# A change to a kernel

A Trainium2 kernel in Tile. Each change is traced through the code before it is run; then its result is given, and at the end why.

## The inputs

From the reference program:

~~~python
D_MODEL = 1024
BATCH = 1
SEQ = 1024
DEPTH = 2
DEC_BATCH = 8
DEC_SEQ = 1
PAST_LEN = 1024
PAGE_SIZE = 128
N_MIXERS = 2
N_A = (DEPTH + 1) // 2
N_B = DEPTH // 2
D_RNN = D_MODEL
LRU_BLOCKS = 4
LRU_BW = D_RNN // LRU_BLOCKS
LRU_C = 8.0
CONV_W = 4
N_HEADS = 16
N_KV = 4
GROUP = N_HEADS // N_KV
HEAD_DIM = 64
Q_DIM = N_HEADS * HEAD_DIM
KV_DIM = N_KV * HEAD_DIM
QKV_DIM = Q_DIM + 2 * KV_DIM
WINDOW = 128
BLOCK = WINDOW
D_FF = 4 * D_MODEL
RMS_EPS = 1e-6
NEG_INF = -1e30
kernel_name = "hybrid_rglru_swa_sink_decoder_step"
_drawn_inputs = setup_inputs
def setup_inputs(seed: int = 0) -> dict:
    key = jax.random.key(seed)
    ks = jax.random.split(key, 24)
    f32 = jnp.float32
    w_buf = min(WINDOW, PAST_LEN)
    def nrm(k, shape, scale):
        return jax.random.normal(k, shape, f32) * scale
    u = jax.random.uniform(ks[15], (N_A, D_RNN), f32, minval=0.9, maxval=0.999)
    a_base = u ** (1.0 / LRU_C)
    lam = jnp.log(a_base) - jnp.log1p(-a_base)
    return {
        "x_prompt": nrm(ks[0], (BATCH, SEQ, D_MODEL), 1.0),
        "x_sample": nrm(ks[1], (DEC_BATCH, DEC_SEQ, D_MODEL), 1.0),
        "state_rglru_h": nrm(ks[2], (N_A, DEC_BATCH, D_RNN), 0.5),
        "state_rglru_conv": nrm(ks[3], (N_A, DEC_BATCH, CONV_W - 1, D_RNN), 1.0),
        "cache_swa_k": nrm(ks[4], (N_B, DEC_BATCH, w_buf, N_KV, HEAD_DIM), 1.0),
        "cache_swa_v": nrm(ks[5], (N_B, DEC_BATCH, w_buf, N_KV, HEAD_DIM), 1.0),
        "norm_mix_g": 1.0 + nrm(ks[6], (DEPTH, D_MODEL), 0.02),
        "norm_mlp_g": 1.0 + nrm(ks[7], (DEPTH, D_MODEL), 0.02),
        "lru_w_in": nrm(ks[8], (N_A, D_MODEL, 2 * D_RNN), D_MODEL ** -0.5),
        "lru_conv_w": nrm(ks[9], (N_A, CONV_W, D_RNN), CONV_W ** -0.5),
        "lru_conv_b": nrm(ks[10], (N_A, D_RNN), 0.01),
        "lru_w_a": nrm(ks[11], (N_A, LRU_BLOCKS, LRU_BW, LRU_BW), LRU_BW ** -0.5),
        "lru_b_a": nrm(ks[12], (N_A, D_RNN), 0.01),
        "lru_w_x": nrm(ks[13], (N_A, LRU_BLOCKS, LRU_BW, LRU_BW), LRU_BW ** -0.5),
        "lru_b_x": nrm(ks[14], (N_A, D_RNN), 0.01),
        "lru_lambda": lam,
        "lru_w_out": nrm(ks[16], (N_A, D_RNN, D_MODEL), D_RNN ** -0.5),
        "attn_w_qkv": nrm(ks[17], (N_B, D_MODEL, QKV_DIM), D_MODEL ** -0.5),
        "attn_q_norm": 1.0 + nrm(ks[18], (N_B, HEAD_DIM), 0.02),
        "attn_k_norm": 1.0 + nrm(ks[19], (N_B, HEAD_DIM), 0.02),
        "attn_sinks": nrm(ks[20], (N_B, N_HEADS), 0.5),
        "attn_w_out": nrm(ks[21], (N_B, Q_DIM, D_MODEL), Q_DIM ** -0.5),
        "mlp_w_up": nrm(ks[22], (DEPTH, D_MODEL, D_FF), D_MODEL ** -0.5),
        "mlp_w_down": nrm(ks[23], (DEPTH, D_FF, D_MODEL), 0.7 * D_FF ** -0.5),
    }
def setup_inputs(seed=0):
    import zlib
    import numpy as np
    out = dict(_drawn_inputs(seed))
    spreads = {}
    factors = {'norm_mlp_g': 2.911,
     'lru_b_a': 25.613,
     'lru_b_x': 8.0,
     'attn_q_norm': 45.392,
     'attn_k_norm': 7.856,
     'attn_sinks': 200.0}
    for name, (base, spread) in spreads.items():
        noise = np.random.default_rng([zlib.crc32(name.encode()), seed]).standard_normal(out[name].shape)
        drawn = base * np.exp(spread * noise) if base else spread * noise
        out[name] = __import__('jax').numpy.asarray(drawn.astype(out[name].dtype))
    for name, factor in factors.items():
        out[name] = (out[name] * factor).astype(out[name].dtype)
    return out
~~~

## The kernel

This version passes the check below. Parts that the changes do not touch are left out, as marked.

~~~python
import math
from contextlib import ExitStack
import numpy as np
import concourse.bass as bass
import concourse.tile as tile
from concourse import mybir
from concourse._compat import with_exitstack
F32 = mybir.dt.float32
F32R = mybir.dt.float32r
AF = mybir.ActivationFunctionType
ALU = mybir.AluOpType
PSUM = bass.MemoryType.PSUM
P = 128
D = 1024
M8 = D // P
SEQ = 1024
NS = 8
T = SEQ + NS
CH = T // 3
NCH = 3
DFF = 4096
NB = SEQ // P
HALF = T // 2
NCK = 5
NSP = [14, 15]
CHUNKS = [[range(3 * c, min(3 * c + 3, 14)) for c in range(NCK)],
          [[14, 0, 1]] + [range(3 * c - 1, 3 * c + 2) for c in range(1, NCK)]]
KEPT = [None, 14]
RQ = 2 * P * 3
QT = T // 4
NPAIR = DFF // (2 * P)
EPS = 1e-6
MASKED = 256.0 * 1e30
SLOPES = [2.0 ** (-8.0 * (h + 1) / 16.0) for h in range(16)]
HEAD_PERM = [((2 * (t // 4) + u) * 4 + t % 4) for t in range(8) for u in range(2)]
VEC = {}
# ... lines 37 to 45 left out
NVEC = _off
C_DIST, C_ID, C_BLK = 0, 256, 384
NCONST = 512
LRU = [(s[0], int(s[1])) for s in (
    "c1 c0 x4 g0 c2 c3 r0 c4 x5 s0 g1 c5 r1 x7 x6 s1 g2 r2 s2 c7 o5 c6 o0 o1 o3 g3 r3 s3 o6 o2 o4 o7").split()]
@with_exitstack
def trunk(ctx: ExitStack, tc: tile.TileContext, I, O):
    nc = tc.nc
    pe, act, dve, pool, sp = nc.tensor, nc.scalar, nc.vector, nc.gpsimd, nc.sync
    cp = ctx.enter_context(tc.tile_pool(name="cp", bufs=1))
    ap = ctx.enter_context(tc.tile_pool(name="ap", bufs=33))
    wp = ctx.enter_context(tc.tile_pool(name="wp", bufs=12))
    rp = ctx.enter_context(tc.tile_pool(name="rp", bufs=2))
# ... lines 59 to 63 left out
    def swap_banks(name):
        open_banks.close()
        psum["pool"] = open_banks.enter_context(tc.tile_pool(name=name, bufs=8, space=PSUM, reuse_waits="tile"))
    swap_banks("p0")
    def swap_small(name, bufs):
        open_small.close()
        small["kind"] = name[0]
        small["pool"] = open_small.enter_context(tc.tile_pool(name=name, bufs=bufs, reuse_waits="tile"))
    swap_small("s0", 9)
    cnt = [0]
    def nm(s):
        cnt[0] += 1
        return f"{s}{cnt[0]}"
    def A(s="a"):
        return ap.tile([P, T], F32, tag="A", name=nm(s))
    def W(s="w"):
        return wp.tile([P, T], F32, tag="W", name=nm(s))
    def S(s="s"):
        return small["pool"].tile([P, CH], F32, tag="S", name=nm(s))
    BANKS = {"N": 1, "P": 3, "S": 2, "T": 1, "O": 1}
    ring = ["P", "P", "P", "S", "S", "T", "O"]
    turn = [0]
    def B(tag=None):
        if tag is None:
            tag = ring[turn[0] % len(ring)]
            turn[0] += 1
        return psum["pool"].tile([P, 512], F32, tag=tag, bufs=BANKS[tag], name=nm("b" + tag))
    def DB(tag):
        return psum["pool"].tile([P, 1024], F32, tag="D" + tag, bufs=2 if tag == "G" else 1, name=nm("bD"))
    def quarters(x):
        return x.rearrange("p (b c) -> p b c", b=2)
    def inner(d):
        return quarters(d)[:, :, 0:QT]
    def r_(x):
        return x.bitcast(F32R)
    def cs(c):
        return slice(c * CH, (c + 1) * CH)
    con = cp.tile([P, NCONST], F32, name="con")
    ones = cp.tile([P, P], F32, name="ones")
    pool.memset(ones, 1.0 / D)
    vec = cp.tile([P, NVEC], F32, name="vec")
    aux = cp.tile([P, CH], F32, name="aux")
# ... lines 106 to 109 left out
    def V(n, m=0):
        o, _ = VEC[n]
        return vec[:, o + m:o + m + 1]
    def VV(n):
        o, w = VEC[n]
        return vec[:, o:o + w]
    eps = V("eps")
    raws = []
    def fetch(n):
        while len(raws) < min(n, len(units)):
# ... lines 120 to 123 left out
            if not direct:
                raws.append(small["pool"].tile([P, RQ], F32, tag="Q", name=nm("raw")))
            elif name[:2] == "ds" and j >= 2:
                raws.append(A("raw"))
            else:
                raws.append(rp.tile([P, D], F32, tag="R", name=nm("raw")))
            with ExitStack() as s:
# ... lines 131 to 135 left out
                if j == 34 or name[:2] == "ds":
                    last[name] = ins
    def split_unit(raw, alloc, eng, parts=1):
        hi, lo = alloc("wh"), alloc("wl")
        for q in range(parts):
            sl = slice(q * D // parts, (q + 1) * D // parts)
            act.copy(r_(hi[:, sl]), raw[:, sl])
            eng.tensor_tensor(r_(lo[:, sl]), raw[:, sl], hi[:, sl], ALU.subtract)
        return hi, lo
    units = []
    loaded = {}
    def add_units(name, src, n, alloc=lambda j: W):
        for j in range(n):
            units.append((name, j, src[j], alloc(j)))
    for o in [("x", m) for m in range(4)] + LRU:
        if o[0] == "g":
            units.append(("gate", o[1], I["w_gate"][o[1]], W))
        elif o[0] in "xo":
            m = o[1] + (8 if o[0] == "x" else 0)
            units.append(("in", m, I["w_in"][m], W))
    add_units("wo0", I["w_out0"], 8, lambda j: W if j < 6 else A)
    for layer in range(2):
        add_units(f"up{layer}", I["w_up"][layer], 2 * NPAIR, lambda j: None)
        for b in range(4 * NCK):
            for j in range(2):
                units.append((f"dn{layer}", 2 * b + j, I[f"w_dn{layer}"][2 * b + j][:, 0:2 * P * len(CHUNKS[layer][b // 4])], None))
        add_units(f"ds{layer}", I[f"w_dn{layer}"][8 * NCK:], 2 * (NPAIR - NSP[layer]), lambda j: W)
        if layer == 0:
            for n, t in (("k", 0), ("q", 0), ("v", 0), ("v", 1), ("q", 1), ("q", 2), ("q", 3), ("k", 1),
                         ("q", 4), ("q", 5), ("q", 6), ("q", 7)):
                units.append((n, t, I["w_qkv"][{"q": 0, "k": 8, "v": 10}[n] + t], W))
            add_units("wo1", I["w_out1"], 8, lambda j: A if j in (2, 3) else W)
    index = {(n, j): k for k, (n, j, _, _) in enumerate(units)}
    nloaded = [0]
    def ensure(k):
        while nloaded[0] <= min(k, len(units) - 1):
            n, j, _, alloc = units[nloaded[0]]
            fetch(nloaded[0] + (4 if n[:2] == "dn" else 2))
            if alloc is None:
                loaded[(n, j)] = raws[nloaded[0]]
            else:
                loaded[(n, j)] = split_unit(raws[nloaded[0]], alloc, dve, 2 if nloaded[0] < 4 else 1)
            nloaded[0] += 1
    def unit(n, j, ahead=2):
        k = index[(n, j)]
        for _ in range(ahead):
            if k + 1 < len(units) and units[k + 1][3] is not None:
                k += 1
        ensure(k)
        return loaded.pop((n, j))
    def passes(w, x):
        (wh, wl), (xh, xl) = w, x
        return ((wh, xh), (wh, xl), (wl, xh))
    def mm_steps(outs, w, xs, chunks, col=lambda k: k * P, ks=None):
        nk = len(xs)
        for k in ks or range(nk):
            for a, (wt, xt) in enumerate(passes(w if isinstance(w, tuple) else w[k], xs[k])):
                for o, c in zip(outs, chunks):
                    last["mm"] = pe.matmul(o, lhsT=r_(wt[:, col(k):col(k) + P]), rhs=r_(xt[:, cs(c)]),
                                           start=(k == 0 and a == 0), stop=(k == nk - 1 and a == 2)).ins
            yield
    def run(steps):
        for _ in steps:
            pass
    def mm_group(*args, **kw):
        run(mm_steps(*args, **kw))
    def banks3(tag=None):
        return [B(tag)[:, :CH] for _ in range(NCH)]
    def proj(w, xs, **kw):
        for c in range(NCH):
            o = B()[:, :CH]
            mm_group([o], w, xs, [c], **kw)
            yield c, o
    last = {}
    def proj_many(ws, xs, evac):
        for c in range(NCH):
            for i, w in enumerate(ws):
                o = B()[:, :CH]
                mm_group([o], w, xs, [c])
                evac(i, c, o)
    def split_act_dve(hi, lo, src, sl, eng=dve):
        act.copy(r_(hi[:, sl]), src)
        eng.tensor_tensor(r_(lo[:, sl]), src, hi[:, sl], ALU.subtract)
    def block_sums(ps, s, w):
        hi, lo = S("shi"), S("slo")
        act.copy(r_(hi), s)
        dve.tensor_tensor(r_(lo), s, hi, ALU.subtract)
        pe.matmul(ps, lhsT=r_(w), rhs=r_(hi), start=True, stop=False)
        pe.matmul(ps, lhsT=r_(w), rhs=r_(lo), start=False, stop=True)
    class SumSq:
        def __init__(self, eng=dve):
            self.eng = eng
            self.parts = []
        def add(self, x, m):
            s = S("sq")
            act.activation(s, x, AF.Square)
            if m in (0, M8 - 1) or (m == M8 // 2 and self.eng is not dve):
                self.parts.append(s)
            else:
                eng = self.eng if m < M8 // 2 else dve
                eng.tensor_tensor(self.parts[-1], self.parts[-1], s, ALU.add)
        def total(self, ps):
            s = self.parts[0]
            for x in self.parts[1:]:
                dve.tensor_tensor(s, s, x, ALU.add)
            block_sums(ps, s, ones)
    def rstd_m2(ps, out=None):
        r0, q = S("r0"), S("q")
        act.activation(q, ps, AF.Ln, bias=eps)
        act.activation(r0, q, AF.Exp, scale=-0.5)
        last["rstd"] = act.activation(q, r0, AF.Square).ins
        dve.scalar_tensor_tensor(q, ps, eps, q, ALU.add, ALU.mult)
        out = r0 if out is None else out
        dve.scalar_tensor_tensor(out, q, -3.0, r0, ALU.add, ALU.mult)
        return out
    def token_factors(ssq, out=None):
        ps = B("N")[:, :CH]
        with tc.high_priority():
            ssq.total(ps)
            return rstd_m2(ps, out)
    def norm_chunk(ssq, xs, gname, hs, c, engs=(dve, dve)):
        r = token_factors(ssq)
        for m in range(M8):
            t = S("t")
            dve.scalar_tensor_tensor(t, xs[m][:, cs(c)], V(gname, m), r, ALU.mult, ALU.mult)
            split_act_dve(hs[m][0], hs[m][1], t, cs(c), engs[m % 2])
    def pin_tables():
        tc.keep_in_program_order(act.preload_act_table_set("natural_log_exp_and_others"))
    def down_steps(w, srcs, xs, gname, hs, before=None, after=None, col=lambda m, k: k * P, early=0):
        for c in range(NCH):
            ssq = SumSq() if gname else None
            held = []
            if c == 0 and early:
                held = banks3("P")
                for m in range(3):
                    before(m, -1)
                    yield from mm_steps([held[m]], w(m), srcs, [c], col=lambda k: col(m, k), ks=range(early))
            for m in range(M8):
                if before:
                    before(m, c)
                o, ks = (held[m], range(early, M8)) if m < len(held) else (B("P" if held and m == 3 else None)[:, :CH], None)
                yield from mm_steps([o], w(m), srcs, [c], col=lambda k: col(m, k), ks=ks)
                dve.tensor_tensor(xs[m][:, cs(c)], o, xs[m][:, cs(c)], ALU.add)
                if after:
                    after(m, c)
                if gname:
                    with tc.high_priority():
                        ssq.add(xs[m][:, cs(c)], m)
            if gname:
                norm_chunk(ssq, xs, gname, hs, c)
    def entry_steps(w, srcs, xs, gname, r, spill, before, after, early=0):
        stats = []
        for c in range(NCH):
            ssq = SumSq()
            held = []
            if c == 0 and early:
                held = banks3("P")
                for m in range(3):
                    before(m, -1)
                    yield from mm_steps([held[m]], w(m), srcs, [c], ks=range(early))
            for m in range(M8):
                if m == 4 and stats:
                    factors(stats.pop(), B("N"))
                before(m, c)
                o, ks = (held[m], range(early, M8)) if m < len(held) else (B("P" if held and m == 3 else None)[:, :CH], None)
                yield from mm_steps([o], w(m), srcs, [c], ks=ks)
                x, y = xs[m][:, cs(c)], S("y")
                dve.tensor_tensor(y, o, x, ALU.add)
                act.dma_start(spill[m][:, cs(c)], y)
                ssq.add(y, m)
                act.activation(x, y, AF.Copy, scale=V(gname, m))
                if c == NCH - 1:
# ... lines 308 to 310 left out
    def factors(stat, ps):
        ssq, out = stat
        ssq.total(ps[:, :CH])
        rstd_m2(ps[:, :CH], out)
    def out_proj(name, srcs, xsrc, gname, r, spill, **kw):
        xs, ws = [], []
        def need(n):
            while len(ws) < n:
                m = len(ws)
                ws.append(unit(name, m, 0))
                xs.append(A("x"))
                sp.dma_start(xs[m], xsrc[m])
        rs["tok"] = xs
        return xs, need, entry_steps(lambda m: ws[m], srcs, xs, gname, r, spill, **kw)
    H0, H1 = slice(0, HALF), slice(HALF, T)
    def op_of(src, alloc, n):
        t = alloc("op")
        act.copy(r_(t[:, 0:n]), src)
        dve.tensor_tensor(r_(t[:, n:2 * n]), src, t[:, 0:n], ALU.subtract)
        return t[:, 0:n], t[:, n:2 * n]
    def op_at(hi, lo):
        act.copy(r_(hi), lo)
        dve.tensor_tensor(r_(lo), lo, hi, ALU.subtract)
        return hi, lo
    class TokenOps:
        def __init__(self, xs):
            self.pairs = [(xs[2 * j], xs[2 * j + 1]) for j in range(4)]
            self.ops = {n: [] for n in ("B11", "B21", "T3", "T2", "T1", "T4", "B22")}
        def make(self, name, js=range(4)):
            for j in js:
                self.ops[name].append(getattr(self, name)(*self.pairs[j], j))
        def early(self, m):
            j = m // 2
            if m < 4:
                self.make("B11", [m])
            if m >= 6:
                self.make("B21", (2 * m - 12, 2 * m - 11))
            e, o = self.pairs[j]
            if m % 2 == 0:
                dve.tensor_tensor(e[:, H0], e[:, H1], e[:, H0], ALU.subtract)
            else:
                dve.tensor_tensor(e[:, H1], o[:, H1], e[:, H1], ALU.subtract)
        def B11(self, e, o, j):
            return op_of(e[:, H0], A, HALF)
        def B21(self, e, o, j):
            return op_of(o[:, H0], A, HALF)
        def B22(self, e, o, j):
            return op_of(o[:, H1], A, HALF)
        def T3(self, e, o, j):
            return op_of(e[:, H1], A, HALF)
        def T2(self, e, o, j):
            dve.tensor_tensor(e[:, H1], o[:, H1], e[:, H0], ALU.subtract)
            return op_of(e[:, H1], A, HALF)
        def T1(self, e, o, j):
            return op_of(e[:, H0], A if j else W, HALF)
        def T4(self, e, o, j):
            dve.tensor_tensor(o[:, H0], o[:, H0], e[:, H1], ALU.subtract)
            return op_of(o[:, H0], A, HALF)
    BY = {1: ("A11", "B11"), 2: ("A12", "B21"), 3: ("S4", "B22"), 4: ("A22", "T4"),
          5: ("S1", "T1"), 6: ("S2", "T2"), 7: ("S3", "T3")}
    LOOK = 4
    ORDER = (1, 2, 6, 7, 5, 4, 3)
    SOON = (8, 9, 10, 11, 12, 13, 15)
    PROG = [("up", q, i) for q in (0, 1) for i in (1, 2)] + [("up", q, i) for i in (3, 7, 6, 5, 4) for q in (0, 1)]
    PROG += [("up", q, i) for q in range(2, NPAIR) for i in ORDER]
    NUP = len(PROG)
    PROG += [("dn", b, i) for b in range(4 * NCK) for i in ORDER]
    SUMS = {"S1": ("A21", "A22", ALU.add), "S2": ("S1", "A11", ALU.subtract),
            "S3": ("A11", "A21", ALU.subtract), "S4": ("A12", "S2", ALU.subtract)}
    class PairWeights:
        def __init__(self, layer):
            self.layer = layer
            self.builds = []
            for key in dict.fromkeys((kind, q) for kind, q, _ in PROG):
                names = ["A11", "A12", "+S1", "+S2", "+S3", "S2", "+S4", "A22", "S3", "S1", "S4"]
                if key in (("up", 0), ("up", 1)):
                    names = ["A11", "A12", "+S1", "+S2", "+S3", "+S4", "A22", "S4", "S3", "S2", "S1"]
                self.builds += [(key, n) for n in names]
            self.src = {}
            self.ops = {}
            self.n = 0
# ... lines 392 to 409 left out
        def build(self, upto):
            while self.n < min(upto, len(self.builds)):
                key, name = self.builds[self.n]
                if name[0] == "+":
                    self.source(key, name[1:])
                else:
                    x = self.source(key, name)
                    self.ops[key, name] = op_of(x, W, self.src[key]["w"])
                self.n += 1
        def take(self, n):
            kind, q, i = PROG[n]
            k = (kind, q), BY[i][0]
            self.build(self.builds.index(k) + 1)
            return self.ops.pop(k)
        def look(self, n):
            kind, q, i = PROG[n]
            if n < 2 * len(ORDER):
                upto = self.builds.index(((kind, q), BY[i][0])) + 1 + LOOK
            else:
                upto = self.builds.index(((kind, q), "A11")) + SOON[ORDER.index(i)]
            self.build(upto)
    def product(d, first, w, xs):
        n = len(xs)
        for j, (xh, xl) in enumerate(xs):
            for a, (wt, xt) in enumerate(((w[0], xh), (w[0], xl), (w[1], xh))):
                for b in range(2):
                    pe.matmul(d[:, 512 * b:512 * b + QT], lhsT=r_(wt[:, j * P:j * P + P]),
                              rhs=r_(xt[:, QT * b:QT * b + QT]),
                              start=first and j == 0 and a == 0, stop=j == n - 1 and a == 2,
                              skip_group_check=not first)
    def ahead_of_up(tok, pw, m):
        if 1 <= m <= 3:
            pw.build((0, 2, 7, 11)[m])
        tok.early(m)
    def load(src, n):
        t = A("tl")
        pool.dma_start(t[:, n:2 * n], src)
        return t[:, 0:n], t[:, n:2 * n]
    PLACE = {n: slice(k * HALF, (k + 1) * HALF) for k, n in enumerate(("B11", "T3", "B21", "B22", "T1", "T2", "T4"))}
    class Ahead:
        def __init__(self, layer):
            self.sums = hsum[layer]
            self.chunks = CHUNKS[layer]
            self.left = {c: [(BY[i][1], p) for i in ORDER for p in ks if p != KEPT[layer]] for c, ks in enumerate(self.chunks)}
            self.count = {c: len(x) for c, x in self.left.items()}
            self.ops = {c: {n: [] for n in PLACE} for c in range(NCK)}
            self.raw = []
        def fetch(self, c, upto, step):
            done = self.count[c] - len(self.left[c])
            for _ in range(max(0, min(upto - done, len(self.left[c])))):
                name, p = self.left[c].pop(0)
                self.raw.append((step, c, name, load(self.sums[p][:, PLACE[name]], HALF)))
        def split(self, step):
            with tc.issue_after(last["copy"]):
                while self.raw and self.raw[0][0] <= step - 4:
                    _, c, name, t = self.raw.pop(0)
                    self.ops[c][name].append(op_at(*t))
    def sums_of(e, o, to):
        t = small["pool"].tile([P, T], F32, tag="U", name=nm("ts"))
        def put(k, x):
            act.dma_start(to[:, k * HALF:k * HALF + x.shape[1]], x)
# ... lines 471 to 481 left out
    def sums_kept(e, o, ops):
        t = small["pool"].tile([P, T], F32, tag="U", name=nm("ts"))
        def put(name, src):
            ops[name].append(op_of(src, A, HALF))
# ... lines 486 to 504 left out
        hs, raw = [], []
        xs = xd
        xs[:] = [None] * M8
        st, stores = {}, []
        def last_tile(k):
            lo, hi = A("hdl"), A("hdh")
            pool.dma_start(lo, hid[layer][k])
            return hi, lo
# ... lines 513 to 588 left out
        ws = [unit(f"ds{layer}", j, min(2, rest - 1 - j)) for j in range(rest)]
# ... lines 590 to 592 left out
    def attention(hs):
        qg = cp.tile([P, 1], F32, name="qg")
        kg = cp.tile([P, 1], F32, name="kg")
        nsink = cp.tile([P, 16], F32, name="nsink")
        nsink_row = cp.tile([P, 1], F32, name="nsink_row")
# ... lines 598 to 604 left out
        ks = aux[:, P:P + 2 * NS].rearrange("p (t n) -> p t n", t=2)
        den = [cp.tile([P, 4], F32, name=f"den{i}") for i in range(4)]
        def take_out(o):
            s, x = S("sq"), S("x")
            act.activation(s, o, AF.Square)
            act.copy(x, o)
            return s, x
        def qk_norm(sx, gcol):
            s, x = sx
            st = B("N")[:, :CH]
            pe.matmul(st, lhsT=blk, rhs=s, start=True, stop=True)
            r = rstd_m2(st)
            dve.scalar_tensor_tensor(x, x, gcol, r, ALU.mult, ALU.mult)
            return x
        kst = {}
        qs = {}
        lower, upper = slice(0, P // 2), slice(P // 2, P)
        def parts(x):
            hi = S("hi")
            act.copy(r_(hi), x)
            dve.tensor_tensor(r_(x), x, hi, ALU.subtract)
            return hi, x
# ... lines 627 to 671 left out
        def vblk(b, p):
            h = b // 4
            o = (b % 4) * 256 + p * P
            return [x[:, o:o + P] for x in v_tiles[h]]
        def v_proj():
            w = [unit("v", 0, 1), unit("v", 1, 1)]
            def mms(o, sl):
                n = 0
                for k in range(M8):
                    wh, wl = w[k // 4]
                    xh, xl = hs[k]
                    ws = slice((k % 4) * 256, (k % 4) * 256 + 256)
                    for xt, wt in ((xh, wh), (xh, wl), (xl, wh)):
                        pe.matmul(o, lhsT=r_(xt[:, sl]), rhs=r_(wt[:, ws]), start=(n == 0), stop=(n == 3 * M8 - 1))
                        n += 1
            for b2 in range(NB // 2):
                ps = B("S")
                for j in range(2):
                    b = 2 * b2 + j
                    mms(ps[:, j * 256:j * 256 + 256], slice(b * P, b * P + P))
                hi, lo = v_tiles[b2 // 2]
                d = slice((b2 % 2) * 512, (b2 % 2) * 512 + 512)
                act.copy(r_(hi[:, d]), ps)
                dve.tensor_tensor(r_(lo[:, d]), ps, hi[:, d], ALU.subtract)
                if b2 == 3:
                    vo = S("vo")
                    act.copy(vo[:, :256], ps[:, 256:512])
                    sp.dma_start(O["v"], vo[:, :256])
            ps = B("T")
            mms(ps[:NS, :256], slice(SEQ, T))
            vo = S("vo")
            act.copy(vo[:NS, :256], ps[:NS, :256])
            sp.dma_start(vnew.rearrange("h (n j) -> (h n) j", n=4), vo[:NS, :256])
        bias2 = A("bias")
        ses = [W("se"), W("se")]
# ... lines 707 to 709 left out
        STEPS = [(t, b) for t in range(6) for b in range(NB)]
        STEPS += [(t, b) for t, lo, up in ((6, 0, 4), (7, 0, 4), (6, 4, 8), (7, 4, 8)) for b in range(lo, up)]
        J7 = STEPS.index((7, 3)) + 2
        osm = aux[:, 2 * P:2 * P + 8 * NS].rearrange("p (t n) -> p t n", t=8)
        live = {}
        def heads(t):
            p, i = divmod(t, 4)
            return [(2 * p + u) * 4 + i for u in range(2)]
        def bias_of(t):
            for u, hd in enumerate(heads(t)):
                o = (t % 2) * 512 + u * 256
                pool.tensor_scalar(bias2[:, o:o + 256], distM, -SLOPES[hd], 0.0, ALU.mult, ALU.add)
        def stage_a(j):
            t, b = STEPS[j]
            p, i = divmod(t, 4)
            if b == 0:
                bias_of(t)
            se, dn, s = ses[j % 4], den[j % 4], B("S")
            hd = heads(t)
            pool.tensor_copy(se[:, :, 256], nsink[:, hd[0]:hd[1] + 1:4])
            k0 = max(b - 1, 0) * P
            n = P if b == 0 else 2 * P
            for u in range(2):
                for a, y in enumerate(kst[p][u]):
                    pe.matmul(s[:, u * 256:u * 256 + 256], lhsT=r_(qs[t][u][:, b * P:b * P + P]), rhs=r_(y[:, k0:k0 + 256]),
                              start=(a == 0), stop=(a == 1))
            for u in range(2):
                o = (t % 2) * 512 + u * 256 + 256
                dve.tensor_tensor_reduce(
                    se[:, u, 256 - n:256], s[:, u * 256:u * 256 + n], bias2[:, o - n:o],
                    scale=-1.0, scalar=nsink[:, hd[u]:hd[u] + 1], op0=ALU.add, op1=ALU.min, accum_out=dn[:, u:u + 1])
                act.activation(se[:, u, 256 - n:257], se[:, u, 256 - n:257], AF.Exp, scale=-1.0,
                               bias=dn[:, u:u + 1], accum_out=dn[:, 2 + u:3 + u])
            dve.reciprocal(dn[:, 2:4], dn[:, 2:4])
            for u in range(2):
                e = se[:, u, 256 - n:256]
                pool.tensor_scalar(e, e, dn[:, 2 + u:3 + u], 0.0, ALU.mult, ALU.add)
        def stage_b(j):
            b = STEPS[j][1]
            se, pt = ses[j % 4], B("T")
            first = 1 if b == 0 else 0
            for h in range(first, 2):
                for u in range(2):
                    pe.transpose(pt[:, h * 256 + u * P:h * 256 + u * P + P], se[:, u, h * P:h * P + P], ident)
            pw = W("pt")
            hi, lo = pw[:, 0:512], pw[:, 512:1024]
            d = slice(256 * first, 512)
            act.copy(r_(hi[:, d]), pt[:, d])
            dve.tensor_tensor(r_(lo[:, d]), pt[:, d], hi[:, d], ALU.subtract)
            live["pt", j] = (hi, lo)
        def stage_c(j):
            t, b = STEPS[j]
            p = t // 4
            if b == 0 and t < 6:
                outs[t] = A("o")
            if b % 2 == 0:
                live["o"] = B("O")
            op = live["o"]
            hi, lo = live.pop(("pt", j))
            first = 1 if b == 0 else 0
            o = op[:, (b % 2) * 256:(b % 2) * 256 + 256]
            n = 0
            for h in range(first, 2):
                vh, vl = vblk(b - 1 + h, p)
                d = slice(h * 256, h * 256 + 256)
                for x, y in ((vh, hi), (vh, lo), (vl, hi)):
                    pe.matmul(o, lhsT=r_(x), rhs=r_(y[:, d]), start=(n == 0), stop=(n == 3 * (2 - first) - 1))
                    n += 1
            if b % 2 == 1:
                dst = slice((b - 1) * P, (b + 1) * P)
                for u in range(2):
                    h = slice(64 * u, 64 * u + 64)
                    src = op[h, :].rearrange("p (b u q) -> p b u q", b=2, u=2)[:, :, u, :]
                    d = [x[h, dst].rearrange("p (b q) -> p b q", b=2) for x in ((outs[t],) if t < 6 else ohl[t])]
                    if t < 6:
                        (dve.tensor_copy if u else act.copy)(d[0], src)
                    else:
                        last["o"] = act.copy(r_(d[0]), src).ins
                        dve.tensor_tensor(r_(d[1]), src, d[0], ALU.subtract)
        kc, vc, zs = [], [], []
        def load_cache():
            z = S("z")
            sp.dma_start(z[:, 129:257], I["dist_s"])
            zs.append(z)
            for p in range(2):
                kt = A("kc")
                kv = kt[:, :D].rearrange("p (n j) -> p n j", n=NS)
                sp.dma_start(kv[:, :, 0:127], I["k_cache"][p])
                dve.tensor_copy(kv[:, :, 127], ks[:, p, :])
                sp.dma_start(O["ks"][p], kt[:, :D])
                kc.append(kv)
            for h in range(2):
                vt = A("vc")
                vv = vt[:, :D].rearrange("p (n j) -> p n j", n=4)
                for part in (slice(0, 112), slice(112, 127)):
                    sp.dma_start(vv[part], I["v_cache"][part, 4 * h:4 * h + 4, :])
                sp.dma_start(vt[127:128, :D], vnew[h:h + 1, :])
                sp.dma_start(O["vs"][h], vt[:, :D])
                vc.append(vv)
        def samples():
# ... lines 810 to 823 left out
            dd = cp.tile([P, 2], F32, name="dd")
# ... lines 825 to 852 left out
        def filler():
            for t in range(1, 8):
                if t == 4:
                    yield from proj_steps(("k", 1), unit("k", 1, 1), lambda *a: k_evac(1, *a))
                yield from proj_steps(("q", t), unit("q", t, 1 if t < 7 else 0), lambda *a, t=t: q_evac(t, *a))
        def split_o(t, sl):
            if t not in ohl:
                ohl[t] = (A("oh"), A("ol"))
            split_act_dve(ohl[t][0], ohl[t][1], outs[t][:, sl], sl)
        def between(m, c):
            if c < 0 or (m, c) == (3, 0):
                need(m + 1)
            if m >= 4 and c == 0:
                need(min(m + 2, M8))
            if (m, c) == (6, 0):
                load_cache()
            if (m, c) == (1, 1):
                side.append(samples())
            if (m, c) == (0, 2):
                for t in range(8):
                    split_act_dve(ohl[t][0], ohl[t][1], osm[:, t, :], slice(SEQ, T))
        side = []
        fill = filler()
        def take(n):
            for _ in range(n):
                next(fill, None)
        NJ = 8 * NB
# ... lines 880 to 885 left out
        for j in range(NJ):
# ... lines 887 to 902 left out
            if J0 <= j < J0 + 6:
                split_o(j - J0, cs(0))
            if J0 <= j < J0 + 8 and (j - J0) % 2:
                ensure(index["wo1", (j - J0) // 2])
            if j == J0 + 5:
# ... lines 908 to 912 left out
        stage_c(NJ - 1)
        for t in range(6):
            with tc.issue_after(last["o"]):
                split_o(t, slice(CH, SEQ))
        for _ in fill:
            for s in side:
                next(s, None)
        return xs
    warm, wo = S("warm"), B("N")
    pool.memset(warm[:, :P], 1.0)
    for _ in range(9):
        pe.matmul(wo[:, :P], lhsT=warm[:, :P], rhs=warm[:, :P], start=True, stop=True)
    xs = [A("x") for _ in range(M8)]
    raws += [A("raw") for _ in range(2)]
    order = {}
    def queue(eng, op, *a, **kw):
        with ExitStack() as s:
            if eng in order:
                s.enter_context(tc.issue_after(order[eng]))
            order[eng] = op(*a, **kw).ins
    def put_x(eng, ms, c):
        for m in ms:
            queue(eng, eng.dma_start, xs[m][:, cs(c)], I["xT"][m][:, cs(c)])
    def put_w(q):
        for u in range(2):
            queue(sp, sp.dma_start, raws[u][:, 256 * q:256 * q + 256], units[u][2][:, 256 * q:256 * q + 256])
    put_x(act, (1, 2, 3), 0)
    put_x(sp, (0,), 0)
    put_w(0)
    put_w(1)
    put_x(sp, (4, 5), 0)
    put_w(2)
    put_x(sp, (6, 7), 0)
    put_w(3)
    with tc.issue_after(order[sp]):
        fetch(4)
    for c in (1, 2):
        put_x(sp, range(M8), c)
    order.pop(act)
    pin_tables()
    act.copy(r_(ones), ones)
    hs = [(A("hh"), A("hl")) for _ in range(M8)]
    gw = 4 * M8
    dve.tensor_scalar(vec[:, :gw], vec[:, :gw], -0.5, None, ALU.mult)
    sp8 = cp.tile([P, M8], F32, name="sp8")
    nsp8 = cp.tile([P, M8], F32, name="nsp8")
    soft = S("soft")
    lam, with_e, with_z = VV("lam"), soft[:, 0:M8], soft[:, M8:2 * M8]
    act.activation(with_e, lam, AF.Abs)
    act.activation(with_e, with_e, AF.Exp, scale=-1.0)
    pool.tensor_scalar(with_z, with_e, 1.0, 2.0, ALU.mult, ALU.add)
    dve.reciprocal(with_z, with_z)
    pool.tensor_tensor(with_z, with_z, with_e, ALU.mult)
    pool.tensor_tensor(with_e, with_z, with_z, ALU.mult)
    pool.tensor_scalar(sp8, with_e, 1.0 / 19.0, 1.0 / 17.0, ALU.mult, ALU.add)
    for k in range(7, -1, -1):
        pool.tensor_tensor(sp8, sp8, with_e, ALU.mult)
        pool.tensor_scalar(sp8, sp8, 1.0, 1.0 / (2 * k + 1), ALU.mult, ALU.add)
    pool.tensor_tensor(sp8, sp8, with_z, ALU.mult)
    pool.tensor_scalar(sp8, sp8, 16.0, 0.0, ALU.mult, ALU.add)
    pool.tensor_scalar(with_e, lam, -8.0, 0.0, ALU.mult, ALU.max)
    pool.tensor_tensor(sp8, sp8, with_e, ALU.add)
    pool.tensor_scalar(nsp8, sp8, -1.0, 0.0, ALU.mult, ALU.add)
    rx = A("rt")
    def tokens(c, ms):
        for m in ms:
            x, (hi, lo), g = xs[m][:, cs(c)], hs[m], V("g_mix0", m)
            queue(act, act.activation, r_(hi[:, cs(c)]), x, AF.Copy, scale=g)
            queue(dve, dve.scalar_tensor_tensor, r_(lo[:, cs(c)]), x, g, hi[:, cs(c)], ALU.mult, ALU.subtract)
    def squares(c):
        ssq = SumSq()
        with tc.issue_after(order[act]), tc.issue_after(order[dve]):
            for m in range(M8):
                ssq.add(xs[m][:, cs(c)], m)
        return ssq
    def factor(ssq, c):
        with tc.issue_after(last["mm"]):
            token_factors(ssq, rx[:, cs(c)])
    queue(sp, sp.dma_start, con, I["con"])
    cst = cp.tile([P, M8, 3, NS], F32, name="cst")
    pre = aux[:, 2 * P:2 * P + M8 * NS].rearrange("p (m n) -> p m n", m=M8)
    tap = S("tap")[:, :M8 * NS].rearrange("p (m n) -> p m n", m=M8)
    queue(sp, sp.dma_start, cst, I["conv_state"])
    h0 = cp.tile([P, M8, NS], F32, name="h0")
    queue(sp, sp.dma_start, h0, I["h_state"])
    sp.dma_start(O["conv"][:, :, 3:19].rearrange("p m (k n) -> p m k n", k=2), cst[:, :, 1:3, :])
    for k in range(3):
        wk = VV(f"cw{k}").unsqueeze(2).broadcast_to([P, M8, NS])
        pool.tensor_tensor(tap if k else pre, cst[:, :, k, :], wk, ALU.mult)
        if k:
            pool.tensor_tensor(pre, pre, tap, ALU.add)
    xcs = {}
    ys = {}
    xrc = {}
    IN_W = (2, 3, 5, 6, 7)
    def conv_evac(m, c, o):
        if c == 0:
            xrc[m] = (A("xr"), (W if m in IN_W else A)("xc"))
        xr, xc = xrc[m]
        with tc.high_priority():
            last["xr", m] = dve.tensor_tensor(xr[:, cs(c)], o, rx[:, cs(c)], ALU.mult).ins
        act.activation(xc[:, cs(c)], xr[:, cs(c)], AF.Identity, scale=V("cw3", m), bias=V("cb", m))
    def conv(m):
        xr, xc = xrc.pop(m)
        with tc.issue_after(last["xr", m if m < 6 else 6]):
            for d, w in ((1, "cw2"), (2, "cw1"), (3, "cw0")):
                dve.scalar_tensor_tensor(xc[:, d:SEQ], xr[:, 0:SEQ - d], V(w, m), xc[:, d:SEQ], ALU.mult, ALU.add)
            dve.tensor_tensor(xc[:, SEQ:T], xc[:, SEQ:T], pre[:, m, :], ALU.add)
        pool.dma_start(O["conv"][:, m, 19:27], xr[:, SEQ:T])
        pool.dma_start(O["conv"][:, m, 0:3], xr[:, SEQ - 3:SEQ])
        hi, lo = A("xch"), A("xcl")
        split_act_dve(hi, lo, xc, slice(0, T))
        xcs[m] = (hi, lo)
        ys[m] = xc
    def xr_stage(m):
        for c, o in proj(unit("in", 8 + m, 3), hs):
            conv_evac(m, c, o)
    def xr_first():
        ws = [tuple(W("w") for _ in range(2)) for _ in range(2)]
        nloaded[0] = 2
        pair = [B()[:, :CH] for _ in range(2)]
        for q in range(4):
            tokens(0, (2 * q,))
            sl = slice(256 * q, 256 * q + 256)
            for u, (hi, lo) in enumerate(ws):
                queue(act, act.copy, r_(hi[:, sl]), raws[u][:, sl])
                queue(dve, dve.tensor_tensor, r_(lo[:, sl]), raws[u][:, sl], hi[:, sl], ALU.subtract)
            tokens(0, (2 * q + 1,))
            for k in (2 * q, 2 * q + 1):
                for o, w in zip(pair, ws):
                    mm_group([o], w, hs, [0], ks=(k,))
        with tc.issue_after(order[act]), tc.issue_after(order[dve]):
            ws += [unit("in", 8 + m, 3 - m) for m in (2, 3)]
        tokens(1, range(M8))
        pending = [(0, 0, pair[0]), (1, 0, pair[1])]
        ready = [-1]
        def flush():
            for x in [x for x in pending if x[1] <= ready[0]]:
                pending.remove(x)
                conv_evac(*x)
        def group(m, c, ssq=None):
            o = B()[:, :CH]
            for k, _ in enumerate(mm_steps([o], ws[m], hs, [c])):
                if k == 3 and ssq:
                    ready[0] += 1
                    factor(ssq, ready[0])
                    flush()
            pending.append((m, c, o))
            flush()
        with tc.issue_after(last["mm"]):
            group(2, 0)
        group(3, 0)
        s0 = squares(0)
        group(0, 1)
        group(1, 1, s0)
        tokens(2, range(M8))
        s1 = squares(1)
        group(2, 1)
        group(3, 1)
        s2 = squares(2)
        group(0, 2, s1)
        group(1, 2)
        group(2, 2, s2)
        group(3, 2)
    rr = {}
    def gates(kb):
        w = unit("gate", kb, 3)
        xk = [xcs.pop(2 * kb), xcs.pop(2 * kb + 1)]
        for mm in range(2):
            for g, b in ((1, "bx"), (0, "ba")):
                ri = A("ri")
                for c, o in proj(w, xk, col=lambda k: k * 512 + g * 256 + mm * P):
                    with tc.high_priority():
                        last["gate"] = act.activation(ri[:, cs(c)], o, AF.Sigmoid, bias=V(b, 2 * kb + mm)).ins
                if g:
                    dve.tensor_tensor(ri, ri, ys[2 * kb + mm], ALU.mult)
                rr[2 * kb + mm, g] = ri
    def recur(kb):
        ms = (2 * kb, 2 * kb + 1)
        for m in ms:
            act.activation(ys[m], rr[m, 0], AF.Tanh, scale=sp8[:, m:m + 1])
        with tc.issue_after(last["gate"]):
            for m in ms:
                act.activation(rr[m, 0], rr[m, 0], AF.Exp, scale=nsp8[:, m:m + 1])
        for m in ms:
            r, t = rr[m, 0], ys[m]
            for c in range(NCH):
                a2 = S("a2")
                act.activation(a2, r[:, cs(c)], AF.Square)
                dve.scalar_tensor_tensor(t[:, cs(c)], a2, 1.0, t[:, cs(c)], ALU.add, ALU.mult)
        for m in ms:
            act.activation(ys[m], ys[m], AF.Sqrt)
    def scans(kb):
        for m in (2 * kb, 2 * kb + 1):
            r, i, t = rr.pop((m, 0)), rr.pop((m, 1)), ys[m]
            with tc.issue_after(last["xr", 6 if kb else 5]):
                dve.tensor_tensor(i, t, i, ALU.mult)
            dve.tensor_tensor_scan(t[:, :SEQ], r[:, :SEQ], i[:, :SEQ], 0.0, ALU.mult, ALU.add)
            pool.tensor_tensor(t[:, SEQ:T], r[:, SEQ:T], h0[:, m, :], ALU.mult)
            pool.tensor_tensor(t[:, SEQ:T], t[:, SEQ:T], i[:, SEQ:T], ALU.add)
            pool.dma_start(O["h"][:, m, :], t[:, SEQ - 1:T])
    gos = {}
    def gate_out(m):
        y = ys.pop(m)
        for c, o in proj(unit("in", m, 3 if ("o", m) != LRU[-1] else 0), hs):
            g = S("g")
            dve.tensor_tensor(g, o, rx[:, cs(c)], ALU.mult)
            act.activation(g, g, AF.Gelu_apprx_tanh)
            dve.tensor_tensor(y[:, cs(c)], y[:, cs(c)], g, ALU.mult)
        hi, lo = A("goh"), A("gol")
        split_act_dve(hi, lo, y, slice(0, T))
        gos[m] = (hi, lo)
    stages = {"x": xr_stage, "c": conv, "g": gates, "r": recur, "s": scans, "o": gate_out}
# ... lines 1126 to 1133 left out
    def ahead(layer):
        pw = rs[layer] = PairWeights(layer)
        def f(m):
            if m == 0:
                rs["tok"] = TokenOps(rs["tok"])
            ahead_of_up(rs["tok"], pw, m)
        return f
    def mlp(layer, r, spill, gnext, after):
        swap_banks(f"pu{layer}")
        return mlp_products(layer, rs.pop("tok"), rs.pop(layer), r, None, spill, gnext, after)
    r0 = A("rt")
    xs, need, steps = out_proj("wo0", gl, I["xT"], "g_mlp0", r0, spill0, before=lambda m, c: need(m + 1), after=ahead(0))
    run(steps)
    def keep(m, c):
        act.dma_start(spill[m][:, cs(c)], xd[m][:, cs(c)])
    hs = mlp(0, r0, spill0, "g_mix1", keep)
    attention(hs)
    def store(m, c):
        sp.dma_start(O["y"][m][:, cs(c)], xd[m][:, cs(c)])
    mlp(1, rs["r1"], spill1, None, store)
_OUT_SHAPES = {
# ... lines 1155 to 1158 left out
    "v": (P, 256),
    "ks": (2, P, D),
    "vs": (2, P, D),
}
def _constants():
    con = np.zeros((P, NCONST), np.float32)
    qi = np.arange(P)[:, None]
    si = np.arange(2 * P)[None, :]
    dist = qi + P - si
    con[:, C_DIST:C_DIST + 256] = np.where((dist >= 0) & (dist < P), dist, MASKED)
    con[:, C_ID:C_ID + P] = np.eye(P)
    h = np.arange(P) // 64
    con[:, C_BLK:C_BLK + P] = (h[:, None] == h[None, :]) / 64.0
    dist_s = np.ascontiguousarray(np.broadcast_to((127 - np.arange(P)).astype(np.float32), (P, P)))
    return con, dist_s
def _mtiles(w):
    k, n = w.shape
    return w.reshape(k // P, P, n // P, P).transpose(2, 1, 0, 3).reshape(n // P, P, k)
def _pair_blocks(w):
    k, n = w.shape
    t = w.reshape(k // 256, 2, P, n // 256, 2, P).transpose(3, 4, 1, 2, 0, 5).reshape(n // 256, 2, 2, P, 2 * k // 4)
    xy = np.stack([np.stack([t[:, 1, 0], t[:, 0, 0]], 2), np.stack([t[:, 0, 1], t[:, 1, 1]], 2)], 1)
    return xy.reshape(n // P, P, k)
def _down_units(w, chunks):
    out = []
    pairs = w.reshape(NPAIR, 2 * P, -1)
    for ks in chunks:
        b = _pair_blocks(np.concatenate([pairs[k] for k in ks]))
        out.append(np.concatenate([b, np.zeros((len(b), P, D - b.shape[2]), b.dtype)], 2))
    rest = w[2 * P * sum(len(c) for c in chunks):]
    return np.concatenate(out + [rest.reshape(len(rest) // P, P, D)])
def _layout(a):
    f = lambda n: np.asarray(a[n])
    out = {}
    x = np.concatenate([f("x_prompt")[0], f("x_sample")[:, 0]], 0)
    out["xT"] = x.T.reshape(M8, P, T)
    out["w_in"] = _mtiles(f("lru_w_in")[0])
    out["w_gate"] = np.stack([f("lru_w_a")[0], f("lru_w_x")[0]], 1).reshape(4, 2, 2, P, 256).transpose(0, 3, 2, 1, 4).reshape(4, P, D)
    out["w_out0"] = _mtiles(f("lru_w_out")[0])
    out["w_up"] = np.stack([_pair_blocks(f("mlp_w_up")[l]) for l in range(2)])
    for l in range(2):
        out[f"w_dn{l}"] = _down_units(f("mlp_w_down")[l], CHUNKS[l])
    perm = np.concatenate([np.arange(h * 64, h * 64 + 64) for h in HEAD_PERM])
    wqkv = f("attn_w_qkv")[0]
    wv = wqkv[:, 1280:1536].reshape(2, 4, P, 256).transpose(0, 2, 1, 3).reshape(2, P, D)
    out["w_qkv"] = np.concatenate([_mtiles(wqkv[:, perm]), _mtiles(wqkv[:, 1024:1280]), wv])
    out["w_out1"] = _mtiles(f("attn_w_out")[0][perm])
    vec = np.zeros((P, NVEC), np.float32)
    def put(n, v):
        o, w = VEC[n]
        vec[:, o:o + w] = v
    cols = lambda v: v.reshape(M8, P).T
    put("g_mix0", cols(f("norm_mix_g")[0]))
    put("g_mix1", cols(f("norm_mix_g")[1]))
    put("g_mlp0", cols(f("norm_mlp_g")[0]))
    put("g_mlp1", cols(f("norm_mlp_g")[1]))
    for k in range(4):
        put(f"cw{k}", cols(f("lru_conv_w")[0, k]))
    put("cb", cols(f("lru_conv_b")[0]))
    put("ba", cols(f("lru_b_a")[0]))
    put("bx", cols(f("lru_b_x")[0]))
    put("lam", cols(f("lru_lambda")[0]))
    put("qg", np.tile(f("attn_q_norm")[0], 2)[:, None])
    put("kg", np.tile(f("attn_k_norm")[0], 2)[:, None])
# ... lines 1223 to 1229 left out
    out["con"], out["dist_s"] = _constants()
    out["conv_state"] = f("state_rglru_conv")[0].reshape(NS, 3, M8, P).transpose(3, 2, 1, 0)
    out["h_state"] = f("state_rglru_h")[0].reshape(NS, M8, P).transpose(2, 1, 0)
    kc = f("cache_swa_k")[0][:, 1:]
    out["k_cache"] = kc.reshape(NS, 127, 2, P).transpose(2, 3, 0, 1)
    out["v_cache"] = f("cache_swa_v")[0][:, 1:].reshape(NS, 127, 256).transpose(1, 0, 2)
    return {k: np.ascontiguousarray(v) for k, v in out.items()}
def _build(arrays):
    import concourse.bacc as bacc
    nc = bacc.Bacc("TRN2", target_bir_lowering=False, num_devices=1)
    I = {n: nc.dram_tensor(n, a.shape, mybir.dt.from_np(a.dtype), kind="ExternalInput").ap() for n, a in arrays.items()}
    O = {n: nc.dram_tensor("o_" + n, s, F32, kind="ExternalOutput").ap() for n, s in _OUT_SHAPES.items()}
    with tile.TileContext(nc) as tc:
        trunk(tc, I, O)
    return nc
def kernel(**inputs):
# ... lines 1246 to 1249 left out
    o = {n: np.asarray(r["o_" + n]) for n in _OUT_SHAPES}
    y = o["y"].reshape(D, T).T
    yp = y[:SEQ].reshape(1, SEQ, D)
    ys = y[SEQ:].reshape(NS, 1, D)
    h = o["h"].transpose(2, 1, 0).reshape(9, D)
    hp = h[0].reshape(1, 1, D)
    hsm = h[1:].reshape(1, NS, D)
    cv = o["conv"].transpose(2, 1, 0).reshape(27, D)
    cvp = cv[:3].reshape(1, 1, 3, D)
    cvs = cv[3:].reshape(3, NS, D).transpose(1, 0, 2).reshape(1, NS, 3, D)
    kp = o["k"].reshape(256, P).T.reshape(1, 1, P, 4, 64)
    vp = o["v"].reshape(1, 1, P, 4, 64)
    ks = o["ks"].reshape(2, P, NS, P).transpose(2, 3, 0, 1).reshape(1, NS, P, 4, 64)
    vs = o["vs"].reshape(2, P, 4, 256).transpose(0, 2, 1, 3).reshape(1, NS, P, 4, 64)
    return tuple(np.ascontiguousarray(v) for v in (yp, ys, hp, cvp, kp, vp, hsm, cvs, ks, vs))
~~~

## The check

Each version is built for the chip and then run in the instruction-level simulator with its race detector on. The run must end, and the outputs must be finite and agree with the reference within bounds. A version can fail by a data race, a semaphore race, a deadlock, NaN or inf, wrong values, a read of memory that it has not written, or a refusal by the build. The simulator fills memory that was never written with NaN and refuses most reads of bytes that still belong to an earlier tile. Tile gives a tile its slot at its first write; tiles of one tag take their slots in the order in which the code first writes them, while other ready work may be reordered; a deadlock over slots is found when the kernel is built.

## Change 1, to the kernel above

~~~diff
--- before.py
+++ after.py
@@ -225,15 +225,17 @@
     class SumSq:
         def __init__(self, eng=dve):
             self.eng = eng
+            self.last = None
             self.parts = []
         def add(self, x, m):
             s = S("sq")
-            act.activation(s, x, AF.Square)
+            sq = act.activation(s, x, AF.Square).ins
             if m in (0, M8 - 1) or (m == M8 // 2 and self.eng is not dve):
                 self.parts.append(s)
             else:
                 eng = self.eng if m < M8 // 2 else dve
-                eng.tensor_tensor(self.parts[-1], self.parts[-1], s, ALU.add)
+                self.last = eng.tensor_tensor(self.parts[-1], self.parts[-1], s, ALU.add).ins
+            return sq, self.last
         def total(self, ps):
             s = self.parts[0]
             for x in self.parts[1:]:
@@ -731,8 +733,10 @@
             n = P if b == 0 else 2 * P
             for u in range(2):
                 for a, y in enumerate(kst[p][u]):
-                    pe.matmul(s[:, u * 256:u * 256 + 256], lhsT=r_(qs[t][u][:, b * P:b * P + P]), rhs=r_(y[:, k0:k0 + 256]),
-                              start=(a == 0), stop=(a == 1))
+                    for g in range(2):
+                        g = slice(64 * g, 64 * g + 64)
+                        pe.matmul(s[:, u * 256:u * 256 + 256], lhsT=r_(qs[t][u][g, b * P:b * P + P]), rhs=r_(y[g, k0:k0 + 256]),
+                                  start=(a == 0 and g.start == 0), stop=(a == 1 and g.start == 64))
             for u in range(2):
                 o = (t % 2) * 512 + u * 256 + 256
                 dve.tensor_tensor_reduce(
@@ -934,8 +938,7 @@
         for m in ms:
             queue(eng, eng.dma_start, xs[m][:, cs(c)], I["xT"][m][:, cs(c)])
     def put_w(q):
-        for u in range(2):
-            queue(sp, sp.dma_start, raws[u][:, 256 * q:256 * q + 256], units[u][2][:, 256 * q:256 * q + 256])
+        queue(sp, sp.dma_start, raws[q // 2][:, 512 * (q % 2):512 * (q % 2) + 512], I["w_first"][q])
     put_x(act, (1, 2, 3), 0)
     put_x(sp, (0,), 0)
     put_w(0)
@@ -983,7 +986,8 @@
         ssq = SumSq()
         with tc.issue_after(order[act]), tc.issue_after(order[dve]):
             for m in range(M8):
-                ssq.add(xs[m][:, cs(c)], m)
+                sq, add = ssq.add(xs[m][:, cs(c)], m)
+                order[act], order[dve] = sq, add or order[dve]
         return ssq
     def factor(ssq, c):
         with tc.issue_after(last["mm"]):
@@ -1028,19 +1032,22 @@
         for c, o in proj(unit("in", 8 + m, 3), hs):
             conv_evac(m, c, o)
     def xr_first():
-        ws = [tuple(W("w") for _ in range(2)) for _ in range(2)]
+        wf = [tuple(W("w") for _ in range(2)) for _ in range(2)]
+        first = [wf[k // 4] for k in range(M8)]
+        at = [lambda k, u=u: k // 2 % 2 * 512 + u * 256 + k % 2 * P for u in range(2)]
+        ws = [first, first]
         nloaded[0] = 2
         pair = [B()[:, :CH] for _ in range(2)]
         for q in range(4):
             tokens(0, (2 * q,))
-            sl = slice(256 * q, 256 * q + 256)
-            for u, (hi, lo) in enumerate(ws):
-                queue(act, act.copy, r_(hi[:, sl]), raws[u][:, sl])
-                queue(dve, dve.tensor_tensor, r_(lo[:, sl]), raws[u][:, sl], hi[:, sl], ALU.subtract)
+            sl = slice(512 * (q % 2), 512 * (q % 2) + 512)
+            hi, lo = wf[q // 2]
+            queue(act, act.copy, r_(hi[:, sl]), raws[q // 2][:, sl])
+            queue(dve, dve.tensor_tensor, r_(lo[:, sl]), raws[q // 2][:, sl], hi[:, sl], ALU.subtract)
             tokens(0, (2 * q + 1,))
             for k in (2 * q, 2 * q + 1):
-                for o, w in zip(pair, ws):
-                    mm_group([o], w, hs, [0], ks=(k,))
+                for u in range(2):
+                    mm_group([pair[u]], first, hs, [0], ks=(k,), col=at[u])
         with tc.issue_after(order[act]), tc.issue_after(order[dve]):
             ws += [unit("in", 8 + m, 3 - m) for m in (2, 3)]
         tokens(1, range(M8))
@@ -1052,7 +1059,7 @@
                 conv_evac(*x)
         def group(m, c, ssq=None):
             o = B()[:, :CH]
-            for k, _ in enumerate(mm_steps([o], ws[m], hs, [c])):
+            for k, _ in enumerate(mm_steps([o], ws[m], hs, [c], **({"col": at[m]} if m < 2 else {}))):
                 if k == 3 and ssq:
                     ready[0] += 1
                     factor(ssq, ready[0])
@@ -1193,6 +1200,7 @@
     x = np.concatenate([f("x_prompt")[0], f("x_sample")[:, 0]], 0)
     out["xT"] = x.T.reshape(M8, P, T)
     out["w_in"] = _mtiles(f("lru_w_in")[0])
+    out["w_first"] = out["w_in"][M8:M8 + 2].reshape(2, P, 4, 256).transpose(2, 1, 0, 3).reshape(4, P, 512)
     out["w_gate"] = np.stack([f("lru_w_a")[0], f("lru_w_x")[0]], 1).reshape(4, 2, 2, P, 256).transpose(0, 3, 2, 1, 4).reshape(4, P, D)
     out["w_out0"] = _mtiles(f("lru_w_out")[0])
     out["w_up"] = np.stack([_pair_blocks(f("mlp_w_up")[l]) for l in range(2)])
~~~

### Trace

1. The diff, hunk by hunk.
- `SumSq`: `add` keeps `.ins` of the Square and of the add and returns `(sq, self.last)`. No buffer changes.
- `stage_a`: each score matmul into `s[:, u*256:u*256+256]` (`s = B("S")`, one PSUM tile) becomes two matmuls over operand partitions 0:64 and 64:128. The flags `start` and `stop` move.
- `put_w`: one DMA of 512 columns into `raws[q//2]` from the new input `w_first[q]`.
- `squares`: updates `order[act]` and `order[dve]` after each `add`.
- `xr_first`: `wf` (four W tiles), `first`, `at`; splits of 512 columns; matmuls with `col=at[u]`.
- `group`: passes `col=at[m]` for m < 2.
- `_layout`: `w_first`, shape (4, 128, 512).

2. Does `w_first` hold what the readers expect? `w_in[8:10]` has shape (2, P, 1024). It is reshaped to (u, p, q, 256) and transposed to (q, p, u, 256). So `w_first[q][p, u*256 + j] = w_in[8+u][p, 256q + j]`. In the old layout block k sat at columns `k*128`, so q = k//2 and the offset inside the 256 columns is `(k%2)*128`. `_build` declares every array of the layout as an input, so `I["w_first"]` exists.

3. Who writes `raws[0]` and `raws[1]` before the split reads them?
- q=0: `raws[0][:, 0:512]`; q=1: `raws[0][:, 512:1024]`.
- q=2: `raws[1][:, 0:512]`; q=3: `raws[1][:, 512:1024]`.
The tiles are `A("raw")`, 1032 columns wide, so 1024 fits. The split reads `raws[q//2][:, sl]` with the same `sl = 512*(q%2)...`, so every byte read has a DMA under the same tile name. Both tiles are appended before `fetch(4)`, whose loop `while len(raws) < min(n, len(units))` starts at entry 2.

4. Do the columns `at[u](k)` match? The expression is `((k//2)%2)*512 + u*256 + (k%2)*128`, on the tile pair `first[k] = wf[k//4]`.
- k=0, u=0: `wf[0]`, column 0, q=0.
- k=3, u=1: `wf[0]`, 512+256+128 = 896, q=1, second block of unit 9.
- k=4, u=0: `wf[1]`, column 0, q=2.
- k=7, u=1: `wf[1]`, columns 896:1024, q=3.
Each is the block `w_in[8+u][:, k*128:...]`. `first` is a list, so `w if isinstance(w, tuple) else w[k]` picks `wf[k//4]`. In trip q the matmuls for k = 2q and 2q+1 read only the 512 columns split in that trip. `u=u` binds the lambda's u at creation. `group(0, c)` and `group(1, c)` use the same mapping, and m = 2, 3 keep the default `col`.

5. Accumulation and slots in `xr_first`. `pair[0]` and `pair[1]` are two PSUM tiles. Each group starts at `k == 0 and a == 0` and stops at k=7, a=2, in the same issue order as before. The count of W tiles stays four. `wf[1]` is first written at q=2 rather than q=0, still ahead of the `unit("in", ...)` tiles in code order. `raws[1]` is first written at `put_w(2)`, before the `hs` tiles. `wf[0]` and `wf[1]` are both read until `group(1, 2)`. Before, one pair's last reader was `group(0, 2)`, one group earlier. With `wp` at 12 slots, these four plus four for units 2 and 3 and at most two more from look-ahead leave room.

6. Can the new `order` entries form a cycle? The `with tc.issue_after(order[act]), ...` arguments are evaluated on entry, so updates inside the loop affect only later blocks. `self.last` is None at m=0, and `add or order[dve]` keeps the old value. After `squares(0)`, `tokens(2, ...)` queues behind the Square of m=7 and the add of m=6. Those depend on `xs` chunk 0 and on "S" tag slots. `SumSq` holds two parts plus one transient of 9 slots. `factor(s0, 0)` is traced earlier, in `group(1, 1, s0)`, and needs nothing of `tokens(2)`. `squares(2)` queues behind `squares(1)`, while `s1` and `s2` together hold four parts. Every new edge points from later code to earlier code. Other callers of `add` drop the returned pair.

7. Flags in `stage_a`, for u=0:
- a=0, g=0:64: start=True, stop=False.
- a=0, g=64:128: neither.
- a=1, g=0:64: neither.
- a=1, g=64:128: stop=True.
This is one group per u with one start. The contraction over 128 partitions is split into two halves of 64, so the arithmetic sum is the same. The u=1 start clears the bank's written-bits after the u=0 group has been issued in full, and it clears bits, not data. If the four writes land one after another, the values agree with the old ones.

8. Are the operands legal? `lhsT` is (64, 128) and `rhs` is (64, 256), both starting at partition 0 or both at 64. The Trainium skill, "TensorE: Matmul & The Clock Gate", states that the row tile position follows the start partition of `lhsT` and `rhs`, at 0, 32, 64 or 96, and that matmuls in distinct row groups run concurrently, starting a few nanoseconds apart. Both starts are allowed. The output is unchanged: 128 partitions, 256 fp32 columns, inside one bank. The writers of `qs` and `kst` (`q_evac`, `k_evac`) are left out, but the bytes read are the same ones the full-height matmul read.

9. Do the two halves land one after another? Matmul (a=0, g=0:64) is row tile 0 and the next, (a=0, g=64:128), is row tile 64. Both write the same bytes `s[:, 0:256]` of one bank, on all four quadrants. The Trainium skill, "PSUM — Partial Sum Buffer", states that different row tiles may not access one bank at the same time and that software must synchronise them. It also reports that two such writes into one bank and quadrant raise the collision error at four or more fp32 columns per matmul; here there are 256. In-order start and end on TensorE do not keep the two from overlapping. Within one PSUM tensor Tile gives two TensorE instructions queue order only, which does not suffice across row tiles. No line between the two matmuls adds a wait. The pattern first occurs at `stage_a(0)`, u=0, and repeats with every alternation of g in all 64 steps.

10. Weighing. Steps 2 to 6 close on their indices and edges, so layer 0 and the first MLP should run as before. The split in `stage_a` keeps legal shapes and a correct sum, but it puts unsynchronised writes from two row tiles into one PSUM bank on every schedule. A refusal at build time for this pair, or a simulator that runs the matmuls serially and lets them pass, remains possible; the printed lines do not settle that. The forecast is a PSUM bank conflict reported at the first score matmuls of the attention stage.

Verdict before the run: it fails with a data race (chance of passing: 17 in 100).

### Result

The version failed with a data race.

~~~text
PsumBankConflict: PSUM bank conflict (core 0): PE WRITE(bS1383_12009) and the earlier PE WRITE(bS1383_12009) both use PSUM bank 3, partitions 0-31, and nothing orders them: the earlier instruction is PE instruction #7810 and engine PE is only synchronized with PE instructions through #7664. PSUM collision: two Tensor Engine matmuls from different row tiles (stationary operands at SBUF partitions 0 and 64, tiling mode 64x128) write the same PSUM bank quadrant (partitions 0-127 and 0-127) without ordering. The PE array runs different row tiles of one tiling mode concurrently; on trn2 this is NRT error 1004 (PSUM_COLLISION) at 4 or more fp32 columns per matmul and silently wrong sums at 1-2 columns.
Prior Instruction I-12011 :  PE Matmult wait:S[DMAHW2_49]>=544 out=[dt.float32@bS1383_12009_set:[[512, 128], [1, 256]]] in=[dt.float32r@kh1318_11408_set:[[1032, 64], [1, 256]], dt.float32r@q01329_11462_set:[[1032, 64], [1, 128]]] start_tensor_calc=True stop_tensor_calc=False tile_size=(64, 128) tile_position=(0, 0)  update:S[PE_49]++1
Current Instruction I-12012 :  PE Matmult wait:S[DMAHW3_49]>=544 out=[dt.float32@bS1383_12009_set:[[512, 128], [1, 256]]] in=[dt.float32r@kh1318_11408_set+66048:[[1032, 64], [1, 256]], dt.float32r@q01329_11462_set+66048:[[1032, 64], [1, 128]]] start_tensor_calc=False stop_tensor_calc=False tile_size=(64, 128) tile_position=(64, 0)  update:S[PE_49]++1
~~~

## Trying a fix

Step 9 found it: I-12011 at `tile_position=(0, 0)` and I-12012 at `(64, 0)` are the `g` halves writing `bS1383_12009`, bank 3. A repair must keep one row tile per score bank; full-height matmuls do so without an extra bank or sum.

~~~diff
--- before.py
+++ after.py
@@ -734,8 +734,6 @@
             for u in range(2):
                 for a, y in enumerate(kst[p][u]):
-                    for g in range(2):
-                        g = slice(64 * g, 64 * g + 64)
-                        pe.matmul(s[:, u * 256:u * 256 + 256], lhsT=r_(qs[t][u][g, b * P:b * P + P]), rhs=r_(y[g, k0:k0 + 256]),
-                                  start=(a == 0 and g.start == 0), stop=(a == 1 and g.start == 64))
+                    pe.matmul(s[:, u * 256:u * 256 + 256], lhsT=r_(qs[t][u][:, b * P:b * P + P]), rhs=r_(y[:, k0:k0 + 256]),
+                              start=(a == 0), stop=(a == 1))
             for u in range(2):
                 o = (t % 2) * 512 + u * 256 + 256
~~~

Both score matmuls of a group then contract over all 128 partitions in one row tile, so queue order suffices, and the flags are those of the passing kernel. No tile or slot is added. The `w_first` layout, the column map and the `order` edges stay; the build already accepted them and the run got past them, but their values had not been compared when it stopped. A wrong value there is the main remaining risk, a small one after steps 2 to 6. Chance of passing: 92 in 100.

The patched version passed the check.

The run confirms that the patched version passes, chunk and column changes included; it was not run on a chip. The patch cures the fault and gives up the split of the score matmuls into two row tiles. "A repair must keep one row tile per score bank" is too strong: a real wait between the two halves would also order the writes. The other hunks passed together; no run tested one alone.

## Why change 1 failed

The deciding rule is in the Trainium skill, "PSUM — Partial Sum Buffer": different row tiles may not access one bank at the same time, and software must order them. Before the change, each `(u, a)` was one full-height matmul, so successive writes to the bank came from the same row tile and queue order sufficed.

A chip would be harmed (not run): the same page reports error 1004 at four or more fp32 columns per matmul.

The trace in hindsight. The forecast was right, and step 9 decided it. The result settles both doubts of step 10: the build accepted the pair, and the simulator reported the conflict. The patched version differs from the failing one in the `stage_a` matmuls alone, so the changes that steps 2 to 6 examined pass in the simulator together. Step 5's slot count missed two tiles: `conv_evac` takes a W tile as `xc` for m = 2 and m = 3, while `unit("in", 8 + m, 3 - m)` loads nothing beyond the units of m = 2 and 3, so `xr_first` still needs ten of the 12 slots. Step 8 rested on the left-out `q_evac` and `k_evac`, as it said.

To carry over. When a change splits a matmul's contraction into partition ranges, check whether the pieces become different row tiles writing one PSUM bank with only queue order between them; correct `start` and `stop` flags do not order them.
